# Two-layer conditioned trunk with SSD, stick-breaking and top-k attention branches

A Trainium2 kernel in Tile, and a series of changes to it. Each change is traced through the code, then its result is given.

The kernel runs two layers over 512 tokens of width 1024, held transposed in eight [128, 512] tiles `xt`; each layer normalises and modulates them, feeds an SSD branch, a stick-breaking branch and a top-k masked attention branch, merges the three with gates, and ends in a squared-ReLU MLP. Every large weight product outside `ada` is a list of `Job` objects: `run` loads and splits the next weight piece into float32r high and low parts on the Scalar and Vector engines while `emit_mm` accumulates three matmuls per block into a PSUM bank of `accp`. Branch work lives in generators (`scores`, `topk`, `sbatt`, `dsa`, `ssd`, `fin_ssd`), which `pump` advances a fixed number of yields after each piece and `drain` runs to their end. The order of these Python calls is the order in which tiles of one tag are first written, and Tile derives the semaphores from the reads and writes it sees. SBUF is nearly full: the pools opened before `mk` hold 201.625 KiB per partition and `mk` another 4.5 KiB.

## The kernel

This version passes the check below.

~~~python
import math
from contextlib import ExitStack
import numpy as np
import concourse.bass as bass
import concourse.tile as tile
from concourse import mybir
from concourse._compat import with_exitstack
F32 = mybir.dt.float32
F32R = mybir.dt.float32r
AF = mybir.ActivationFunctionType
ALU = mybir.AluOpType
PSUM = bass.MemoryType.PSUM
DRAM = bass.MemoryType.DRAM
P = 128
T = 512
D = 1024
NK = 8
NTB = 4
DEPTH = 2
EPS = 1e-6
ROPE_THETA = 500000.0
NEG = -1e30
FILL = -3.0e38
TAKEN = -3.2e38
C_Z = 0
C_XBC = 1024
C_DT = 2560
C_SBQ, C_SBK, C_SBV = 2576, 3088, 3600
C_DQ, C_DK = 4112, 4624
C_IQ, C_IK = 4880, 5392
C_G = 5464
M_SH1, M_SC1, M_G1, M_SH2, M_SC2, M_G2 = 0, 8, 16, 24, 32, 40
class Piece:
    __slots__ = ("src", "nk", "k0", "cols", "ms", "job", "first", "last", "H", "L")
class Job:
    def __init__(self, src, nk, cols, ms, rhs, evac, pre=None, bg=(), kbase=0, kstep=4):
        self.src, self.nk, self.cols, self.ms = src, nk, cols, ms
        self.rhs, self.evac, self.pre, self.bg = rhs, evac, pre, bg
        self.kbase, self.kstep = kbase, kstep
        self.ps = None
    def pieces(self):
        out = []
        for k0 in range(0, self.nk, self.kstep):
            p = Piece()
            p.src, p.k0, p.nk = self.src, k0, min(self.kstep, self.nk - k0)
            p.cols, p.ms, p.job = self.cols, self.ms, self
            p.first, p.last = k0 == 0, k0 + self.kstep >= self.nk
            out.append(p)
        return out
@with_exitstack
def tile_trunk(ctx: ExitStack, tc: tile.TileContext, io, out, depth=DEPTH):
    nc = tc.nc
    act, dve, pool, pe, sync = nc.scalar, nc.vector, nc.gpsimd, nc.tensor, nc.sync
    const = ctx.enter_context(tc.tile_pool(name="const", bufs=1))
    lay = ctx.enter_context(tc.tile_pool(name="lay", bufs=2))
    xp = ctx.enter_context(tc.tile_pool(name="xp", bufs=8))
    ap_ = ctx.enter_context(tc.tile_pool(name="ap", bufs=8))
    wp = ctx.enter_context(tc.tile_pool(name="wp", bufs=3))
    pa = ctx.enter_context(tc.tile_pool(name="pa", bufs=16))
    tf = ctx.enter_context(tc.tile_pool(name="tf", bufs=10))
    sm = ctx.enter_context(tc.tile_pool(name="sm", bufs=4))
    yp = ctx.enter_context(tc.tile_pool(name="yp", bufs=2))
    mk = ctx.enter_context(tc.tile_pool(name="mk", bufs=1))
    accp = ctx.enter_context(tc.tile_pool(name="accp", bufs=3, space=PSUM))
    psp = ctx.enter_context(tc.tile_pool(name="psp", bufs=5, space=PSUM))
    drp = ctx.enter_context(tc.tile_pool(name="drp", bufs=2, space=DRAM))
    def tmp():
        return tf.tile([P, T], F32, name="tmp", tag="tmp")
    def hl():
        return (pa.tile([P, T], F32R, name="paH", tag="pa"), pa.tile([P, T], F32R, name="paL", tag="pa"))
    def bank():
        return psp.tile([P, T], F32, name="ps", tag="ps")
    def split(src, H, L):
        act.copy(H, src)
        dve.tensor_sub(L, src, H)
    def mm3(ps, a, b, start, stop):
        pe.matmul(ps, a[0], b[0], start=start, stop=False)
        pe.matmul(ps, a[0], b[1], start=False, stop=False)
        pe.matmul(ps, a[1], b[0], start=False, stop=stop)
    ident = const.tile([P, P], F32, name="ident")
    sync.dma_start(ident, io["k_ident"])
    ones = const.tile([P, P], F32, name="ones")
    dve.memset(ones, 1.0)
    eps = const.tile([P, 1], F32, name="eps")
    dve.memset(eps, EPS)
    cosT = const.tile([P, T], F32, name="cosT")
    sinT = const.tile([P, T], F32, name="sinT")
    selT = const.tile([16, P], F32, name="selT")
    selm = const.tile([16, 8], F32, name="selm")
    causal = const.tile([P, P], F32, name="causal")
    dve.memset(causal, 0.0)
    pool.affine_select(out=causal, in_=causal, pattern=[[-1, P]], compare_op=ALU.is_ge,
                       fill=NEG, base=0, channel_multiplier=1)
    RA = 48 + 8 + 8 + 8 + 12
    RB = 48 + 8 + 8
    vcol = []
    for l in range(depth):
        ra = tmp()[:, :P]
        r0 = 0
        for nm, n in (("ada_b", 48), ("norm1_w", 8), ("norm2_w", 8), ("ssd_norm_w", 8), ("conv_b", 12)):
            sync.dma_start(ra[r0:r0 + n, :], io[nm][l].rearrange("(r c) -> r c", c=P))
            r0 += n
        rb = tmp()[:, :P]
        sync.dma_start(rb[0:48, :], io["conv_w"][l].rearrange("j (r c) -> (j r) c", c=P))
        sync.dma_start(rb[48:56, :], io["c"].rearrange("o (r c) -> (o r) c", c=P))
        sync.dma_start(rb[56:64, :], io["final_norm_w"].rearrange("(r c) -> r c", c=P))
        ps = bank()
        pe.transpose(ps[:, 0:RA], ra[:RA, :], ident[:RA, :RA])
        pe.transpose(ps[:, RA:RA + RB], rb[:RB, :], ident[:RB, :RB])
        v = const.tile([P, RA + RB], F32, name=f"vcol{l}")
        dve.tensor_copy(v, ps[:, 0:RA + RB])
        vcol.append(v)
    sync.dma_start(cosT, io["k_cos"])
    sync.dma_start(sinT, io["k_sin"])
    sync.dma_start(selT, io["k_sel"])
    sync.dma_start(selm, io["k_selm"])
    cc = vcol[0][:, RA + 48:RA + 56]
    cth = const.tile([P, 8], F32, name="cth")
    cs = const.tile([P, 8], F32, name="cs")
    act.activation(cth, cc, AF.Tanh, scale=0.5)
    dve.scalar_tensor_tensor(cs, cth, 1.0, cc, op0=ALU.add, op1=ALU.mult)
    dve.tensor_scalar(cs, cs, 0.5, None, op0=ALU.mult)
    mod = [const.tile([P, 48], F32, name=f"mod{l}") for l in range(depth)]
    def ada(l, units, eng=None):
        wv = io["ada_w"][l].rearrange("(k p) c -> p k c", p=P)
        for i, u in enumerate(units):
            e = eng or dve
            a = tmp()
            for kk in range(4):
                raw = wp.tile([P, 1024], F32, name="raw", tag="raw")
                rv = raw.rearrange("p (k c) -> p k c", k=2)
                sync.dma_start(rv, wv[:, 2 * kk:2 * kk + 2, u * 512:(u + 1) * 512])
                for j in range(2):
                    k = 2 * kk + j
                    if k == 0:
                        act.activation(a, rv[:, j, :], AF.Identity, scale=cs[:, 0:1])
                    else:
                        e.scalar_tensor_tensor(a, rv[:, j, :], cs[:, k:k + 1], a, op0=ALU.mult, op1=ALU.add)
                yield 1
            ps = bank()
            for j in range(4):
                pe.matmul(ps[:, j:j + 1], a[:, j * P:(j + 1) * P], ones[:, 0:1], start=True, stop=True)
            dve.tensor_add(mod[l][:, 4 * u:4 * u + 4], ps[:, 0:4], vcol[l][:, 4 * u:4 * u + 4])
            yield 1
    xin = [None] * 4
    xt = [xp.tile([P, T], F32, name="x", tag="x") for _ in range(NK)]
    x2 = io["x"].rearrange("o t d -> (o t) d")
    for tb in range(NTB):
        xin[tb] = wp.tile([P, 1024], F32, name="xin", tag="wH" if tb % 2 else "wL", bufs=2)
        sync.dma_start(xin[tb], x2[tb * P:(tb + 1) * P, :])
    for _ in ada(0, [2, 3, 0, 1]):
        pass
    for k in range(NK):
        ps = bank()
        for tb in range(NTB):
            pe.transpose(ps[:, tb * P:(tb + 1) * P], xin[tb][:, k * P:(k + 1) * P], ident)
        if k % 2:
            act.copy(xt[k], ps)
        else:
            dve.tensor_copy(xt[k], ps)
    class SumSq:
        def __init__(self):
            self.acc = None
        def add(self, src, eng=None):
            q = tmp()
            act.activation(q, src, AF.Square)
            if self.acc is None:
                self.acc = q
            else:
                (eng or dve).tensor_add(self.acc, self.acc, q)
    def rstd_of(ss, scale):
        ps = bank()
        pe.matmul(ps, ones, ss.acc, start=True, stop=True)
        r = tmp()
        m = tmp()
        q = tmp()
        rs = tf.tile([P, T], F32, name="rstd", tag="rstd", bufs=1)
        act.activation(r, ps, AF.Ln, bias=eps, scale=scale)
        dve.tensor_scalar(m, ps, scale, EPS, op0=ALU.mult, op1=ALU.add)
        act.activation(r, r, AF.Exp, scale=-0.5)
        act.activation(q, r, AF.Square)
        dve.tensor_mul(q, q, m)
        dve.tensor_scalar(q, q, -0.5, 1.5, op0=ALU.mult, op1=ALU.add)
        dve.tensor_mul(rs, r, q)
        return rs
    def modulated(rs, A, sh):
        H, L = [], []
        for k in range(NK):
            u = tmp()
            dve.scalar_tensor_tensor(u, xt[k], A[:, k:k + 1], rs, op0=ALU.mult, op1=ALU.mult)
            h = ap_.tile([P, T], F32R, name="aH", tag="aH")
            lo = ap_.tile([P, T], F32R, name="aL", tag="aL")
            act.activation(h, u, AF.Identity, bias=sh[:, k:k + 1])
            dve.scalar_tensor_tensor(lo, u, sh[:, k:k + 1], h, op0=ALU.add, op1=ALU.subtract)
            H.append(h)
            L.append(lo)
        return H, L
    bgs = {}
    def pump(name, n):
        g = bgs.get(name)
        while g is not None and n > 0:
            try:
                next(g)
            except StopIteration:
                bgs[name] = None
                return
            n -= 1
    def drain(*names):
        for n in names:
            pump(n, 10 ** 9)
    def emit_split(p):
        w = sum(n for _, n in p.cols)
        raw = wp.tile([P, 1024], F32, name="raw", tag="raw")
        rv = raw[:, :p.nk * w].rearrange("p (k c) -> p k c", k=p.nk)
        o = 0
        k0 = p.job.kbase + p.k0
        for ent in p.cols:
            c0, n = ent
            sync.dma_start(rv[:, :, o:o + n], p.src[:, k0:k0 + p.nk, c0:c0 + n])
            o += n
        H = wp.tile([P, 1024], F32R, name="wH", tag="wH", bufs=2)
        L = wp.tile([P, 1024], F32R, name="wL", tag="wL", bufs=2)
        n = p.nk * w
        act.copy(H[:, :n], raw[:, :n])
        dve.tensor_sub(L[:, :n], raw[:, :n], H[:, :n])
        p.H = H[:, :n].rearrange("p (k c) -> p k c", k=p.nk)
        p.L = L[:, :n].rearrange("p (k c) -> p k c", k=p.nk)
    def emit_mm(p):
        j = p.job
        if p.first:
            if j.pre is not None:
                j.pre()
            j.ps = [accp.tile([P, T], F32, name="acc", tag="acc") for _ in j.ms]
        XH, XL = j.rhs()
        for k in range(p.nk):
            kk = p.k0 + k
            for i, (o, m) in enumerate(j.ms):
                a = (p.H[:, k, o:o + m], p.L[:, k, o:o + m])
                mm3(j.ps[i][:m, :], a, (XH[kk], XL[kk]), kk == 0, kk == j.nk - 1)
        if p.last:
            for i in range(len(j.ms)):
                j.evac(i, j.ps[i])
            j.ps = None
    split_done = [0]
    def run(jobs):
        ps = [p for j in jobs for p in j.pieces()]
        for i, p in enumerate(ps):
            if i == 0:
                emit_split(p)
            if i + 1 < len(ps):
                emit_split(ps[i + 1])
            emit_mm(p)
            for name, n in p.job.bg:
                pump(name, n)
    PAIR = [(0, P), (P, P)]
    for l in range(depth):
        V = vcol[l]
        n1, n2, snw = V[:, 48:56], V[:, 56:64], V[:, 64:72]
        w_in = io["w_in"][l].rearrange("(k p) c -> p k c", p=P)
        st = {}
        A1 = lay.tile([P, 8], F32, name="A1")
        A2 = lay.tile([P, 8], F32, name="A2")
        cw = lay.tile([P, 48], F32, name="cw")
        cb = lay.tile([P, 12], F32, name="cb")
        snh = lay.tile([P, 8], F32, name="snh")
        dve.tensor_scalar(cw, V[:, RA:RA + 48], 0.5, None, op0=ALU.mult)
        dve.tensor_scalar(cb, V[:, 72:84], 0.5, None, op0=ALU.mult)
        dve.tensor_scalar(snh, snw, 0.5, None, op0=ALU.mult)
        dve.scalar_tensor_tensor(A1, mod[l][:, M_SC1:M_SC1 + 8], 1.0, n1, op0=ALU.add, op1=ALU.mult)
        dtb = lay.tile([16, 1], F32, name="dtb")
        alog = lay.tile([16, 1], F32, name="alog")
        dsk = lay.tile([16, 1], F32, name="dsk")
        sync.dma_start(dtb, io["dt_bias"][l].rearrange("(h o) -> h o", o=1))
        sync.dma_start(alog, io["a_log"][l].rearrange("(h o) -> h o", o=1))
        sync.dma_start(dsk, io["d_skip"][l].rearrange("(h o) -> h o", o=1))
        na = lay.tile([16, 1], F32, name="na")
        act.activation(na, alog, AF.Exp)
        dve.tensor_scalar(na, na, -1.0, None, op0=ALU.mult)
        dsr = lay.tile([16, 8], F32, name="dsr")
        dve.tensor_scalar(dsr, selm, dsk, None, op0=ALU.mult)
        ps = bank()
        pe.matmul(ps[:, 0:8], selT, dsr, start=True, stop=True)
        dcol = lay.tile([P, 8], F32, name="dcol")
        dve.tensor_copy(dcol, ps[:, 0:8])
        if l == 0:
            ss = SumSq()
            for k in range(NK):
                ss.add(xt[k])
        rs1 = rstd_of(ss, 1.0 / D)
        hH, hL = modulated(rs1, A1, mod[l][:, M_SH1:M_SH1 + 8])
        xd = drp.tile([P, NK, T], F32, name="xd")
        for k in range(NK):
            sync.dma_start(xd[:, k, :], xt[k])
        h_of = lambda: (hH, hL)
        def rope(ps, H, L, scale=None):
            a = tmp()
            b = tmp()
            r = ps.shape[0]
            dve.tensor_mul(a[:r], ps, cosT[:r])
            dve.stream_shuffle(b[:r], ps, [i + 8 if i < 8 else i - 8 if i < 16 else i for i in range(32)])
            pool.tensor_tensor(out=b[:r], in0=b[:r], in1=sinT[:r], op=ALU.mult)
            dve.tensor_add(a[:r], a[:r], b[:r])
            if scale is None:
                act.copy(H[:r], a[:r])
                dve.tensor_sub(L[:r], a[:r], H[:r])
            else:
                act.activation(H[:r], a[:r], AF.Copy, scale=scale)
                dve.scalar_tensor_tensor(L[:r], a[:r], scale, H[:r], op0=ALU.mult, op1=ALU.subtract)
            return a
        iwT = lay.tile([P, 3, 8], F32, name="iwT")
        dtT = lay.tile([P, 4, 16], F32, name="dtT")
        acT = lay.tile([P, 4, 16], F32, name="acT")
        dteT = lay.tile([P, 4, 16], F32, name="dteT")
        cdT = lay.tile([P, 16, 4], F32, name="cdT")
        acd = drp.tile([16, T], F32, name="acd")
        ead = drp.tile([16, T], F32, name="ead")
        def evac_misc(i, ps):
            iH, iL = hl()
            rope(ps[0:64, :], iH, iL)
            act.copy(iH[64:128, :], iH[0:64, :])
            act.copy(iL[64:128, :], iL[0:64, :])
            st["ik"] = (iH, iL)
            s8 = tmp()[:16, :]
            iw = tmp()[:16, :]
            act.activation(s8, ps[96:112, :], AF.Identity, bias=dtb)
            w32 = tmp()
            act.activation(w32[0:32, :], ps[64:96, :], AF.Copy, scale=8.0 ** -0.5)
            pt = bank()
            for tb in range(1, 4):
                pe.transpose(pt[:, (tb - 1) * 8:tb * 8], w32[0:8, tb * P:(tb + 1) * P], ident[:8, :8])
            dve.tensor_copy(iwT, pt[:, 0:24].rearrange("p (a b) -> p a b", a=3))
            e = tmp()[:16, :]
            u = tmp()[:16, :]
            g = tmp()[:16, :]
            act.activation(e, s8, AF.Abs)
            act.activation(e, e, AF.Exp, scale=-1.0)
            dve.tensor_scalar(u, e, 1.0, None, op0=ALU.add)
            act.activation(g, u, AF.Ln)
            dve.tensor_scalar(u, u, -1.0, None, op0=ALU.add)
            dve.tensor_sub(e, e, u)
            act.activation(u, g, AF.Exp, scale=-1.0)
            dve.tensor_mul(e, e, u)
            dve.tensor_add(g, g, e)
            dve.scalar_tensor_tensor(g, s8, 0.0, g, op0=ALU.max, op1=ALU.add)
            dve.tensor_scalar(u, g, na, None, op0=ALU.mult)
            for c in range(4):
                cs_ = slice(c * P, (c + 1) * P)
                dve.tensor_tensor_scan(out=e[:, cs_], data0=ones[:16, :], data1=u[:, cs_], initial=0.0,
                                       op0=ALU.mult, op1=ALU.add)
            act.activation(iw, e, AF.Exp)
            sync.dma_start(acd, e)
            sync.dma_start(ead, iw)
            pt = bank()
            for c in range(4):
                pe.transpose(pt[:, c * 16:c * 16 + 16], g[:, c * P:(c + 1) * P], ident[:16, :16])
                pe.transpose(pt[:, 64 + c * 16:64 + c * 16 + 16], e[:, c * P:(c + 1) * P], ident[:16, :16])
            dve.tensor_copy(dtT, pt[:, 0:64].rearrange("p (a b) -> p a b", a=4))
            dve.tensor_copy(acT, pt[:, 64:128].rearrange("p (a b) -> p a b", a=4))
            dg = tf.tile([16, 16, 4], F32, name="dg", tag="dg", bufs=1)
            dve.tensor_tensor(out=dg, in0=ident[:16, :16].unsqueeze(2).to_broadcast([16, 16, 4]),
                              in1=e.rearrange("p (c i) -> p c i", c=4)[:, :, P - 1].unsqueeze(1).to_broadcast([16, 16, 4]),
                              op=ALU.mult)
            pt = bank()
            pe.matmul(pt[:, 0:64], ones[:16, :], dg.rearrange("p a b -> p (a b)"), start=True, stop=True)
            pv = pt[:, 0:64].rearrange("p (h c) -> p h c", h=16)
            act.activation(cdT, pv, AF.Exp)
            dve.tensor_tensor(out=dteT, in0=pv.rearrange("p h c -> p c h"), in1=acT, op=ALU.subtract)
            act.activation(dteT, dteT, AF.Exp)
            dve.tensor_mul(dteT, dteT, dtT)
        iq = {}
        def evac_iq(j):
            def f(i, ps):
                H, L = hl()
                rope(ps, H, L)
                iq[2 * j + i] = (H, L)
            return f
        sc = [None] + [mk.tile([P, (tb + 1) * P], F32, name=f"sc{tb}") for tb in range(1, 4)]
        def scores():
            ik = st["ik"]
            for tb in range(1, 4):
                w = (tb + 1) * P
                for h in range(8):
                    r = slice((h % 2) * 64, (h % 2) * 64 + 64)
                    q = iq[h // 2]
                    ps = bank()
                    mm3(ps[:, :w], [a[r, tb * P:(tb + 1) * P] for a in q], [a[r, :w] for a in ik], True, True)
                    t = tmp()
                    act.activation(t[:, :w], ps[:, :w], AF.Relu, scale=0.125)
                    wc = iwT[:, tb - 1, h:h + 1]
                    if h == 0:
                        dve.tensor_scalar(sc[tb], t[:, :w], wc, None, op0=ALU.mult)
                    else:
                        dve.scalar_tensor_tensor(sc[tb], t[:, :w], wc, sc[tb], op0=ALU.mult, op1=ALU.add)
                    yield 1
                pool.affine_select(out=sc[tb][:, tb * P:], in_=sc[tb][:, tb * P:], pattern=[[-1, P]],
                                   compare_op=ALU.is_ge, fill=FILL, base=0, channel_multiplier=1)
        def topk():
            for tb in range(1, 4):
                for r in range(16):
                    m8 = sm.tile([P, 8], F32, name="m8", tag="m8")
                    dve.max(out=m8, in_=sc[tb])
                    dve.match_replace(out=sc[tb], in_to_replace=m8, in_values=sc[tb], imm_value=TAKEN)
                    yield 1
                dve.tensor_scalar(sc[tb], sc[tb], TAKEN, NEG, op0=ALU.not_equal, op1=ALU.mult)
        sb = {}
        ysb = yp.tile([P, 4, T], F32R, name="ysbH", tag="yH"), yp.tile([P, 4, T], F32R, name="ysbL", tag="yL")
        def evac_hl(key):
            def f(i, ps):
                H, L = hl()
                split(ps, H, L)
                sb[key[i]] = (H, L)
            return f
        def evac_v(keys, nb=1):
            def f(i, ps):
                v = tmp()
                act.copy(v, ps)
                pt = bank()
                for tb in range(NTB):
                    pe.transpose(pt[:, tb * P:(tb + 1) * P], v[:, tb * P:(tb + 1) * P], ident)
                H, L = hl()
                split(pt, H, L)
                sb[keys[i]] = (H, L)
            return f
        def sbatt(j):
            q, k, v = sb["q", j], sb["k", j], sb["v", j]
            segs = {}
            units = [[(0, 3)], [(1, 3)], [(0, 2), (0, 0)], [(1, 2), (1, 0)], [(0, 1)], [(1, 1)]]
            for un in units:
                ps = bank()
                th = tmp()
                o = 0
                lay_ = []
                for hh, tb in un:
                    w = (tb + 1) * P
                    r = slice(hh * 64, hh * 64 + 64)
                    mm3(ps[:, o:o + w], [a[r, tb * P:(tb + 1) * P] for a in q], [a[r, :w] for a in k], True, True)
                    lay_.append((hh, tb, o, w))
                    o += w
                act.activation(th[:, :o], ps[:, :o], AF.Tanh, scale=0.0625)
                for hh, tb, o_, w in lay_:
                    d = th[:, o_ + w - P:o_ + w]
                    pool.affine_select(out=d, in_=d, pattern=[[-1, P]], compare_op=ALU.is_gt, fill=-1.0,
                                       base=0, channel_multiplier=1)
                nb = tmp()
                dve.tensor_scalar(nb[:, :o], th[:, :o], -0.5, 0.5, op0=ALU.mult, op1=ALU.add)
                inc = tf.tile([P, T + 4], F32, name="inc", tag="inc", bufs=2)
                for n, (hh, tb, o_, w) in enumerate(lay_):
                    io_ = o_ + 2 * n
                    dve.memset(inc[:, io_ + w:io_ + w + 1], 1.0)
                    dve.tensor_tensor_scan(out=inc[:, io_:io_ + w][:, ::-1], data0=nb[:, o_:o_ + w][:, ::-1],
                                           data1=nb[:, o_:o_ + w][:, ::-1], initial=1.0, op0=ALU.mult, op1=ALU.bypass)
                    dve.scalar_tensor_tensor(th[:, o_:o_ + w], th[:, o_:o_ + w], 1.0, inc[:, io_ + 1:io_ + w + 1],
                                             op0=ALU.add, op1=ALU.mult)
                    segs[hh, tb] = th[:, o_:o_ + w]
                yield 1
            po = [None, None]
            vb = [[a.rearrange("p (t d) -> p t d", t=4) for a in v]][0]
            for un in ([(0, 0)], [(1, 0)], [(0, 1), (0, 3)], [(1, 1), (1, 3)], [(0, 2), (1, 2)]):
                ps = bank()
                o = 0
                lay_ = []
                for hh, s in un:
                    for tb in range(s, 4):
                        pe.transpose(ps[:, o + (tb - s) * P:o + (tb - s + 1) * P],
                                     segs[hh, tb][:, s * P:(s + 1) * P], ident)
                    lay_.append((hh, s, o, (4 - s) * P))
                    o += (4 - s) * P
                aH = tf.tile([P, T], F32R, name="atH", tag="atH", bufs=2)
                aL = tf.tile([P, T], F32R, name="atL", tag="atL", bufs=2)
                split(ps, aH, aL)
                for hh, s, o_, w in lay_:
                    if s == 0:
                        po[hh] = bank()
                    mm3(po[hh][:64, s * P:], [a[:, s, hh * 64:hh * 64 + 64] for a in vb],
                        (aH[:, o_:o_ + w], aL[:, o_:o_ + w]), s == 0, s == 2)
                yield 1
            for hh in range(2):
                r = slice(hh * 64, hh * 64 + 64)
                act.activation(ysb[0][r, j, :], po[hh][:64, :], AF.Copy, scale=0.5)
                dve.scalar_tensor_tensor(ysb[1][r, j, :], po[hh][:64, :], 0.5, ysb[0][r, j, :],
                                         op0=ALU.mult, op1=ALU.subtract)
            yield 1
        ydsa = [None, None]
        dq = {}
        def evac_dq(j):
            def f(i, ps):
                H, L = hl()
                rope(ps, H, L, 0.125)
                dq[2 * j + i] = (H, L)
            return f
        def evac_dkv(i, ps):
            if i == 0:
                H, L = hl()
                rope(ps, H, L)
                dq["k"] = (H, L)
            else:
                evac_v([None, ("dv",)])(1, ps)
        def dsa():
            k, v = dq["k"], sb[("dv",)]
            vb = [a.rearrange("p (t d) -> p t d", t=4) for a in v]
            ydsa[0] = yp.tile([P, 4, T], F32R, name="ydH", tag="yH")
            ydsa[1] = yp.tile([P, 4, T], F32R, name="ydL", tag="yL")
            for tb in range(NTB):
                w = (tb + 1) * P
                mask = sc[tb] if tb else causal
                for g in range(2):
                    r = slice(g * 64, g * 64 + 64)
                    pr = []
                    for c in range(4):
                        ps = bank()
                        mm3(ps[:, :w], [a[r, tb * P:(tb + 1) * P] for a in dq[c]], [a[r, :w] for a in k], True, True)
                        t = tmp()
                        mn = sm.tile([P, 2], F32, name="mn", tag="mn", bufs=8)
                        dve.tensor_tensor_reduce(out=t[:, :w], in0=ps[:, :w], in1=mask[:, :w], op0=ALU.add,
                                                 op1=ALU.min, scale=-1.0, scalar=3e38, accum_out=mn[:, 0:1])
                        act.activation(t[:, :w], t[:, :w], AF.Exp, bias=mn[:, 0:1], scale=-1.0,
                                       accum_out=mn[:, 1:2])
                        dve.reciprocal(mn[:, 0:1], mn[:, 1:2])
                        dve.tensor_scalar(t[:, :w], t[:, :w], mn[:, 0:1], None, op0=ALU.mult)
                        pr.append(t)
                        yield 1
                    po = bank()
                    for s in range(tb + 1):
                        ps = bank()
                        for c in range(4):
                            pe.transpose(ps[:, c * P:(c + 1) * P], pr[c][:, s * P:(s + 1) * P], ident)
                        aH = tf.tile([P, T], F32R, name="atH", tag="atH", bufs=2)
                        aL = tf.tile([P, T], F32R, name="atL", tag="atL", bufs=2)
                        split(ps, aH, aL)
                        mm3(po[:64, :], [a[:, s, r] for a in vb], (aH, aL), s == 0, s == tb)
                        yield 1
                    pv = po[:64, :].rearrange("p (a b t) -> p a b t", a=2, b=2)
                    for b in range(2):
                        oH = ydsa[0][b * 64:b * 64 + 64, 2 * g:2 * g + 2, tb * P:(tb + 1) * P]
                        oL = ydsa[1][b * 64:b * 64 + 64, 2 * g:2 * g + 2, tb * P:(tb + 1) * P]
                        act.copy(oH, pv[:, :, b, :])
                        dve.tensor_sub(oL, pv[:, :, b, :], oH)
                    yield 1
        sd = {}
        def conv_silu(ps, ch):
            u = tmp()
            act.activation(u, ps, AF.Identity, scale=cw[:, 36 + ch:37 + ch], bias=cb[:, ch:ch + 1])
            for s in range(1, 4):
                j = 3 - s
                dve.scalar_tensor_tensor(u[:, s:], ps[:, :T - s], cw[:, 12 * j + ch:12 * j + ch + 1], u[:, s:],
                                         op0=ALU.mult, op1=ALU.add)
            th = tmp()
            act.activation(th, u, AF.Tanh)
            dve.scalar_tensor_tensor(u, th, 1.0, u, op0=ALU.add, op1=ALU.mult)
            return u
        def evac_bc(g):
            def f(i, ps):
                u = conv_silu(ps, 8 + 2 * i + g)
                H, L = hl()
                split(u, H, L)
                if i == 0:
                    pt = bank()
                    for c in range(4):
                        pe.transpose(pt[:, c * P:(c + 1) * P], u[:, c * P:(c + 1) * P], ident)
                    bH, bL = hl()
                    split(pt, bH, bL)
                    sd["B", g] = (H, L)
                    sd["Bt", g] = (bH, bL)
                else:
                    sd["C", g] = (H, L)
                    pc = bank()
                    B = sd["B", g]
                    for c in range(4):
                        cs_ = slice(c * P, (c + 1) * P)
                        mm3(pc[:, cs_], [a[:, cs_] for a in B], (H[:, cs_], L[:, cs_]), True, True)
                    cbt = tf.tile([P, T], F32, name="cbt", tag="cbt", bufs=1)
                    act.copy(cbt, pc)
                    sd["CBT", g] = cbt
            return f
        def evac_z(qd):
            def f(i, ps):
                th = tmp()
                act.activation(th, ps, AF.Tanh, scale=0.5)
                dve.scalar_tensor_tensor(th, th, 1.0, ps, op0=ALU.add, op1=ALU.mult)
                sd["z", 2 * qd + i] = th
            return f
        def evac_xs(qd):
            def f(i, ps):
                u = conv_silu(ps, 2 * qd + i)
                sd["xs", 2 * qd + i] = u
            return f
        yz = [None, None]
        sst = {}
        def ssd(qd):
            g = qd // 2
            C, Bt, cbt = sd["C", g], sd["Bt", g], sd["CBT", g]
            xs = [sd["xs", 2 * qd], sd["xs", 2 * qd + 1]]
            if qd == 0:
                yz[0] = yp.tile([P, 4, T], F32, name="yz0", tag="yH")
                yz[1] = yp.tile([P, 4, T], F32, name="yz1", tag="yL")
                sst["ss"] = SumSq()
            xd_ = [hl() for _ in range(2)]
            xe = [hl() for _ in range(2)]
            for cp in range(2):
                pt = bank()
                for ci in range(2):
                    c = 2 * cp + ci
                    for m in range(2):
                        pe.transpose(pt[:, ci * 256 + m * P:ci * 256 + (m + 1) * P], xs[m][:, c * P:(c + 1) * P], ident)
                pv = pt.rearrange("p (c h d) -> p c h d", c=2, h=4)
                for dst, sc_ in ((xd_[cp], dtT), (xe[cp], dteT)):
                    t = tmp()
                    tv = t.rearrange("p (c h d) -> p c h d", c=2, h=4)
                    for ci in range(2):
                        s2 = sc_[:, 2 * cp + ci, 4 * qd:4 * qd + 4].unsqueeze(2).to_broadcast([P, 4, 64])
                        dve.tensor_tensor(out=tv[:, ci], in0=pv[:, ci], in1=s2, op=ALU.mult)
                    split(t, dst[0], dst[1])
                    yield 1
            prev = []
            fp = None
            for c in range(3):
                pst = bank()
                o = (c % 2) * 256
                mm3(pst[:, 0:256], [a[:, c * P:(c + 1) * P] for a in Bt], [a[:, o:o + 256] for a in xe[c // 2]], True, True)
                if c == 0:
                    f_ = tmp()[:, :256]
                    dve.tensor_copy(f_, pst[:, 0:256])
                else:
                    f_ = tmp()[:, :256]
                    dcy = cdT[:, 4 * qd:4 * qd + 4, c].unsqueeze(2).to_broadcast([P, 4, 64])
                    dve.tensor_tensor(out=f_.rearrange("p (h d) -> p h d", h=4),
                                      in0=fp.rearrange("p (h d) -> p h d", h=4), in1=dcy, op=ALU.mult)
                    dve.tensor_add(f_, f_, pst[:, 0:256])
                fp = f_
                H = sm.tile([P, 256], F32R, name="pvH", tag="pvH", bufs=3)
                L = sm.tile([P, 256], F32R, name="pvL", tag="pvL", bufs=3)
                split(f_, H, L)
                prev.append((H, L))
                yield 1
            for m in range(2):
                ch = 2 * qd + m
                acb = tf.tile([P, 2, T], F32, name="acb", tag="acb", bufs=1)
                eac = tmp()
                for hh in range(2):
                    h = 2 * ch + hh
                    nc.scalar.dma_start(acb[:, hh, :], acd[h:h + 1, :].broadcast_to([P, T]))
                    nc.scalar.dma_start(eac[hh * 64:hh * 64 + 64, :], ead[h:h + 1, :].broadcast_to([64, T]))
                poff = bank()
                for c in range(1, 4):
                    cs_ = slice(c * P, (c + 1) * P)
                    mm3(poff[:, cs_], [a[:, m * P:(m + 1) * P] for a in prev[c - 1]], [a[:, cs_] for a in C], True, True)
                y = tmp()
                act.activation(y, xs[m], AF.Identity, scale=dcol[:, ch:ch + 1])
                dve.tensor_mul(eac[:, P:], eac[:, P:], poff[:, P:])
                dve.tensor_add(y[:, P:], y[:, P:], eac[:, P:])
                yield 1
                for hh in range(2):
                    h = 2 * ch + hh
                    e = tmp()
                    acj = acT[:, :, h].unsqueeze(2).to_broadcast([P, 4, P])
                    ev = e.rearrange("p (c i) -> p c i", c=4)
                    dve.tensor_tensor(out=ev, in0=acb[:, hh, :].rearrange("p (c i) -> p c i", c=4), in1=acj,
                                      op=ALU.subtract)
                    pool.affine_select(out=ev, in_=ev, pattern=[[0, 4], [1, P]], compare_op=ALU.is_ge, fill=NEG,
                                       base=0, channel_multiplier=-1)
                    act.activation(e, e, AF.Exp)
                    dve.tensor_mul(e, e, cbt)
                    M = (tf.tile([P, T], F32R, name="atH", tag="atH", bufs=2),
                         tf.tile([P, T], F32R, name="atL", tag="atL", bufs=2))
                    split(e, M[0], M[1])
                    pd = bank()
                    for c in range(4):
                        cs_ = slice(c * P, (c + 1) * P)
                        o = (c % 2) * 256 + (2 * m + hh) * 64
                        mm3(pd[:64, cs_], [a[:, o:o + 64] for a in xd_[c // 2]], [a[:, cs_] for a in M], True, True)
                    r = slice(hh * 64, hh * 64 + 64)
                    dve.tensor_add(y[r, :], y[r, :], pd[:64, :])
                    yield 1
                yo = yz[ch // 4][:, ch % 4, :]
                dve.tensor_mul(yo, y, sd["z", ch])
                sst["ss"].add(yo)
                yield 1
        mg = {}
        tgs = {}
        def gate_job(b, mp, bg):
            def evac(i, ps):
                t = tf.tile([P, T], F32, name="tg", tag="tg", bufs=2)
                act.activation(t, ps, AF.Tanh, scale=0.5)
                tgs[b, 2 * mp + i] = t
            return Job(w_in, 8, [(C_G + b * D + mp * 256, 256)], PAIR, h_of, evac, bg=bg)
        w_bs = io["w_br_ssd"][l].rearrange("(k p) c -> p k c", p=P)
        w_bb = io["w_br_sb"][l].rearrange("(k p) c -> p k c", p=P)
        w_bd = io["w_br_dsa"][l].rearrange("(k p) c -> p k c", p=P)
        w_o = io["w_out"][l].rearrange("(k p) c -> p k c", p=P)
        def br_sb(mp, bg):
            def evac(i, ps):
                m = 2 * mp + i
                mg[m] = xp.tile([P, T], F32, name="mg", tag="x")
                dve.scalar_tensor_tensor(mg[m], tgs[1, m], 1.0, ps, op0=ALU.add, op1=ALU.mult)
            return Job(w_bb, 4, [(mp * 256, 256)], PAIR,
                       lambda: ([ysb[0][:, k, :] for k in range(4)], [ysb[1][:, k, :] for k in range(4)]), evac, bg=bg)
        def br_dsa(mp, bg):
            def evac(i, ps):
                m = 2 * mp + i
                t = tmp()
                dve.scalar_tensor_tensor(t, tgs[2, m], 1.0, ps, op0=ALU.add, op1=ALU.mult)
                dve.tensor_add(mg[m], mg[m], t)
            return Job(w_bd, 4, [(mp * 256, 256)], PAIR,
                       lambda: ([ydsa[0][:, k, :] for k in range(4)], [ydsa[1][:, k, :] for k in range(4)]), evac, bg=bg)
        yf = []
        mH, mL = [], []
        def fin_ssd():
            drain(("ssd", 3))
            st["rs"] = rstd_of(sst["ss"], 0.25 / D)
            yield 1
            for ch in range(8):
                H, L = hl()
                src = yz[ch // 4][:, ch % 4, :]
                act.activation(H, src, AF.Identity, scale=snh[:, ch:ch + 1])
                dve.scalar_tensor_tensor(L, src, snh[:, ch:ch + 1], H, op0=ALU.mult, op1=ALU.subtract)
                yf.append((H, L))
                yield 1
        def br_ssd(mp, bg, pre=None):
            def evac(i, ps):
                m = 2 * mp + i
                t = tmp()
                dve.scalar_tensor_tensor(t, tgs[0, m], 1.0, ps, op0=ALU.add, op1=ALU.mult)
                dve.tensor_mul(t, t, st["rs"])
                dve.tensor_add(t, t, mg[m])
                h = ap_.tile([P, T], F32R, name="aH", tag="aH")
                lo = ap_.tile([P, T], F32R, name="aL", tag="aL")
                act.activation(h, t, AF.Copy, scale=0.5)
                dve.scalar_tensor_tensor(lo, t, 0.5, h, op0=ALU.mult, op1=ALU.subtract)
                mH.append(h)
                mL.append(lo)
            return Job(w_bs, 8, [(mp * 256, 256)], PAIR,
                       lambda: ([a[0] for a in yf], [a[1] for a in yf]), evac, bg=bg, pre=pre)
        ss2 = SumSq()
        def out_job(mp, bg, pre=None):
            def evac(i, ps):
                m = 2 * mp + i
                dve.scalar_tensor_tensor(xt[m], ps, mod[l][:, M_G1 + m:M_G1 + m + 1], xt[m], op0=ALU.mult, op1=ALU.add)
                ss2.add(xt[m])
            return Job(w_o, 8, [(mp * 256, 256)], PAIR, lambda: (mH, mL), evac, bg=bg, pre=pre)
        def reload_x():
            for k in range(NK):
                xt[k] = xp.tile([P, T], F32, name="x", tag="x")
                sync.dma_start(xt[k], xd[:, k, :])
        bgs["scores"] = scores()
        bgs["topk"] = topk()
        for j in range(4):
            bgs["sb", j] = sbatt(j)
        bgs["dsa"] = dsa()
        for j in range(4):
            bgs["ssd", j] = ssd(j)
        bgs["fin"] = fin_ssd()
        if l == 0:
            bgs["ada0"] = ada(0, [4, 5, 8, 9, 6, 7, 10, 11], dve)
        else:
            bgs["ada0"] = None
        jobs = []
        misc = Job(w_in, 8, [(C_IK, 96), (C_DT, 16)], [(0, 112)], h_of, evac_misc, kstep=8)
        jobs.append(misc)
        for j in range(2):
            jobs.append(Job(w_in, 8, [(C_IQ + 256 * j, 256)], PAIR, h_of, evac_iq(j)))
        def qk_job(j, **kw):
            return Job(w_in, 8, [(C_SBQ + P * j, P), (C_SBK + P * j, P)], PAIR, h_of,
                       evac_hl([("q", j), ("k", j)]), **kw)
        def v_job(j, **kw):
            return Job(w_in, 8, [(C_SBV + P * j, 256)], PAIR, h_of, evac_v([("v", j), ("v", j + 1)]), **kw)
        jobs.append(v_job(0, bg=[("scores", 8)]))
        jobs.append(qk_job(0, bg=[("scores", 8), ("topk", 3)]))
        jobs.append(qk_job(1, bg=[(("sb", 0), 3), ("topk", 3)], pre=lambda: drain("scores")))
        jobs.append(v_job(2, bg=[(("sb", 0), 3), ("topk", 3)]))
        jobs.append(qk_job(2, bg=[(("sb", 1), 3), ("topk", 3)], pre=lambda: drain(("sb", 0))))
        jobs.append(qk_job(3, bg=[(("sb", 1), 3), (("sb", 2), 1), ("topk", 3)]))
        def dq_job(j, **kw):
            return Job(w_in, 8, [(C_DQ + P * j, 64), (C_DQ + 256 + P * j, 64),
                                 (C_DQ + P * j + 64, 64), (C_DQ + 256 + P * j + 64, 64)], PAIR, h_of, evac_dq(j), **kw)
        b_sb = [(("sb", 2), 3), (("sb", 3), 2), ("topk", 4)]
        jobs.append(Job(w_in, 8, [(C_DK, 256)], PAIR, h_of, evac_dkv, bg=b_sb, pre=lambda: drain(("sb", 1))))
        jobs.append(dq_job(0, bg=b_sb, pre=lambda: drain(("sb", 2))))
        jobs.append(dq_job(1, bg=b_sb, pre=lambda: drain(("sb", 3))))
        for mp in range(4):
            bgd = [("topk", 6), ("dsa", 5)]
            jobs.append(gate_job(1, mp, bgd))
            jobs.append(br_sb(mp, bgd))
        def bc_job(g, **kw):
            return Job(w_in, 8, [(C_XBC + D + g * P, P), (C_XBC + D + 256 + g * P, P)], PAIR, h_of, evac_bc(g), **kw)
        def xs_job(qd, **kw):
            return Job(w_in, 8, [(C_XBC + qd * 256, 256)], PAIR, h_of, evac_xs(qd), **kw)
        def z_job(qd, **kw):
            return Job(w_in, 8, [(C_Z + qd * 256, 256)], PAIR, h_of, evac_z(qd), **kw)
        for qd in range(4):
            def pre(qd=qd):
                drain("topk")
                drain("dsa")
                if qd:
                    drain(("ssd", qd - 1))
            prev_bg = [(("ssd", qd - 1), 5)] if qd else [("dsa", 5)]
            if qd % 2 == 0:
                jobs.append(bc_job(qd // 2, bg=prev_bg, pre=pre))
                jobs.append(xs_job(qd, bg=prev_bg))
            else:
                jobs.append(xs_job(qd, bg=prev_bg, pre=pre))
            jobs.append(z_job(qd, bg=prev_bg))
            jobs.append(gate_job(2, qd, [(("ssd", qd), 3)]))
            jobs.append(br_dsa(qd, [(("ssd", qd), 3)]))
        for mp in range(4):
            jobs.append(gate_job(0, mp, [(("ssd", 3), 5), ("fin", 2)] if mp < 2 else [("fin", 3)]))
            if mp == 0:
                jobs[-1].pre = None
            jobs.append(br_ssd(mp, [("ada0", 4)], pre=(lambda: drain(("ssd", 3), "fin")) if mp == 0 else None))
        for mp in range(4):
            jobs.append(out_job(mp, [("ada0", 4)], pre=reload_x if mp == 0 else None))
        run(jobs)
        drain("ada0")
        dve.scalar_tensor_tensor(A2, mod[l][:, M_SC2:M_SC2 + 8], 1.0, n2, op0=ALU.add, op1=ALU.mult)
        rs2 = rstd_of(ss2, 1.0 / D)
        h2 = modulated(rs2, A2, mod[l][:, M_SH2:M_SH2 + 8])
        w_up = io["w_up"][l].rearrange("(k p) c -> p k c", p=P)
        w_dn = io["w_down"][l].rearrange("(k p) c -> p k c", p=P)
        if l + 1 < depth:
            bgs["ada1"] = ada(l + 1, [2, 3, 0, 1, 4, 5, 8, 9, 6, 7, 10, 11], dve)
        else:
            bgs["ada1"] = None
        jobs = []
        ss = SumSq()
        for qt in range(4):
            u = {}
            def evac_up(mp, u=u):
                def f(i, ps):
                    m = 2 * mp + i
                    if m % 4 == 0:
                        u["H", m // 4] = yp.tile([P, 4, T], F32R, name="uH", tag="yH")
                        u["L", m // 4] = yp.tile([P, 4, T], F32R, name="uL", tag="yL")
                    r = tmp()
                    act.activation(r, ps, AF.Relu)
                    act.activation(r, r, AF.Square)
                    split(r, u["H", m // 4][:, m % 4, :], u["L", m // 4][:, m % 4, :])
                return f
            for mp in range(4):
                jobs.append(Job(w_up, 8, [(qt * D + mp * 256, 256)], PAIR, lambda: h2, evac_up(mp), bg=[("ada1", 2)]))
            for mp in range(4):
                def evac_dn(i, ps, mp=mp, qt=qt):
                    m = 2 * mp + i
                    dve.scalar_tensor_tensor(xt[m], ps, mod[l][:, M_G2 + m:M_G2 + m + 1], xt[m], op0=ALU.mult, op1=ALU.add)
                    if qt == 3:
                        ss.add(xt[m])
                jobs.append(Job(w_dn, 8, [(mp * 256, 256)], PAIR,
                                lambda u=u: ([u["H", k // 4][:, k % 4, :] for k in range(8)],
                                             [u["L", k // 4][:, k % 4, :] for k in range(8)]),
                                evac_dn, bg=[("ada1", 2)], kbase=8 * qt))
        run(jobs)
        drain("ada1")
    rsf = rstd_of(ss, 1.0 / D)
    fn = vcol[0][:, RA + 56:RA + 64]
    o2 = out.rearrange("o t d -> (o t) d")
    ys = []
    for k in range(NK):
        y = tmp()
        dve.scalar_tensor_tensor(y, xt[k], fn[:, k:k + 1], rsf, op0=ALU.mult, op1=ALU.mult)
        ys.append(y)
    for tb in range(NTB):
        o = wp.tile([P, 1024], F32, name="o", tag="raw")
        for hf in range(2):
            ps = bank()
            for k in range(4):
                pe.transpose(ps[:, k * P:(k + 1) * P], ys[4 * hf + k][:, tb * P:(tb + 1) * P], ident)
            if hf:
                act.copy(o[:, hf * T:(hf + 1) * T], ps)
            else:
                dve.tensor_copy(o[:, hf * T:(hf + 1) * T], ps)
        sync.dma_start(o2[tb * P:(tb + 1) * P, :], o)
def shape_constants():
    half = 8
    inv = np.exp(np.arange(half, dtype=np.float32) * np.float32(-2.0 * math.log(ROPE_THETA) / 16))
    ang = np.arange(T, dtype=np.float32)[None, :] * inv[:, None].astype(np.float32)
    cos, sin = np.cos(ang).astype(np.float32), np.sin(ang).astype(np.float32)
    k_cos = np.ones((P, T), np.float32)
    k_sin = np.zeros((P, T), np.float32)
    for r in (0, 64):
        k_cos[r:r + 8] = cos
        k_cos[r + 8:r + 16] = cos
        k_sin[r:r + 8] = -sin
        k_sin[r + 8:r + 16] = sin
    k_sel = np.zeros((16, P), np.float32)
    k_selm = np.zeros((16, 8), np.float32)
    for h in range(16):
        k_sel[h, (h % 2) * 64:(h % 2) * 64 + 64] = 1.0
        k_selm[h, h // 2] = 1.0
    return {"k_ident": np.eye(P, dtype=np.float32), "k_cos": k_cos, "k_sin": k_sin, "k_sel": k_sel,
            "k_selm": k_selm}
_INS = ["x", "c", "norm1_w", "ada_w", "ada_b", "w_in", "conv_w", "conv_b", "dt_bias", "a_log", "d_skip",
        "ssd_norm_w", "w_br_ssd", "w_br_sb", "w_br_dsa", "w_out", "norm2_w", "w_up", "w_down", "final_norm_w"]
def kernel(**inputs):
    import concourse.bacc as _bacc
    from concourse.bass_utils import run_bass_kernel_spmd as _run
    nc = _bacc.Bacc("TRN2", target_bir_lowering=False, num_devices=1)
    arrays, io = {}, {}
    given = {n: np.ascontiguousarray(inputs[n]) for n in _INS}
    given.update(shape_constants())
    for name, a in given.items():
        arrays[f"in_{name}_dram"] = a
        io[name] = nc.dram_tensor(f"in_{name}_dram", a.shape, mybir.dt.from_np(a.dtype), kind="ExternalInput").ap()
    out = nc.dram_tensor("out_0_dram", (1, T, D), F32, kind="ExternalOutput").ap()
    with tile.TileContext(nc) as tc:
        tile_trunk(tc, io, out)
    r = _run(nc, [arrays], core_ids=[0])
    return r.results[0]["out_0_dram"]
~~~

## The check

Each version is built for the chip and then run in the instruction-level simulator with its race detector on. The run must end, and the outputs must be finite and agree with the reference within bounds. A version can fail by a data race (a PSUM bank conflict among them), a semaphore race, a deadlock, NaN or inf, wrong values, a read of memory that it has not written, or a refusal by the build. The simulator fills memory that was never written with NaN and refuses most reads of bytes that still belong to an earlier tile. Tile gives a tile its slot at its first write; tiles of one tag take their slots in the order in which the code first writes them, while other ready work may be reordered; a deadlock over slots is found when the kernel is built.

## Change 1, to the kernel above

This one passes the check and is taken as given; some later changes start from it.

~~~diff
--- before.py
+++ after.py
@@ -48,7 +48,7 @@
             out.append(p)
         return out
 @with_exitstack
-def tile_trunk(ctx: ExitStack, tc: tile.TileContext, io, out, depth=DEPTH):
+def tile_trunk(ctx: ExitStack, tc: tile.TileContext, io, out, dbg=None, depth=DEPTH):
     nc = tc.nc
     act, dve, pool, pe, sync = nc.scalar, nc.vector, nc.gpsimd, nc.tensor, nc.sync
     const = ctx.enter_context(tc.tile_pool(name="const", bufs=1))
@@ -64,6 +64,16 @@
     accp = ctx.enter_context(tc.tile_pool(name="accp", bufs=3, space=PSUM))
     psp = ctx.enter_context(tc.tile_pool(name="psp", bufs=5, space=PSUM))
     drp = ctx.enter_context(tc.tile_pool(name="drp", bufs=2, space=DRAM))
+    def dump(name, ap):
+        if dbg is not None and name in dbg:
+            sync.dma_start(dbg[name], ap)
+    def dump_hl(name, H, L):
+        if dbg is not None and name in dbg:
+            t = tmp()
+            dve.tensor_add(t, H, L)
+            sync.dma_start(dbg[name], t)
+    def t2(pool_, tag, dt=F32, n=T, name=None, bufs=None):
+        return pool_.tile([P, n], dt, name=name or tag, tag=tag, bufs=bufs)
     def tmp():
         return tf.tile([P, T], F32, name="tmp", tag="tmp")
     def hl():
@@ -394,6 +404,7 @@
                     yield 1
                 pool.affine_select(out=sc[tb][:, tb * P:], in_=sc[tb][:, tb * P:], pattern=[[-1, P]],
                                    compare_op=ALU.is_ge, fill=FILL, base=0, channel_multiplier=1)
+                dump(f"sc{tb}_{l}", sc[tb])
         def topk():
             for tb in range(1, 4):
                 for r in range(16):
@@ -554,6 +565,7 @@
                 H, L = hl()
                 split(u, H, L)
                 if i == 0:
+                    dump(f"B{g}_{l}", u)
                     pt = bank()
                     for c in range(4):
                         pe.transpose(pt[:, c * P:(c + 1) * P], u[:, c * P:(c + 1) * P], ident)
@@ -583,6 +595,7 @@
             def f(i, ps):
                 u = conv_silu(ps, 2 * qd + i)
                 sd["xs", 2 * qd + i] = u
+                dump(f"xs{2 * qd + i}_{l}", u)
             return f
         yz = [None, None]
         sst = {}
~~~

## Change 2, on top of change 1

This one passes the check and is taken as given; a later change starts from it.

~~~diff
--- before.py
+++ after.py
@@ -298,6 +298,8 @@
                 ss.add(xt[k])
         rs1 = rstd_of(ss, 1.0 / D)
         hH, hL = modulated(rs1, A1, mod[l][:, M_SH1:M_SH1 + 8])
+        for k in range(NK):
+            dump_hl(f"h_{k}", hH[k], hL[k])
         xd = drp.tile([P, NK, T], F32, name="xd")
         for k in range(NK):
             sync.dma_start(xd[:, k, :], xt[k])
@@ -360,6 +362,8 @@
             act.activation(iw, e, AF.Exp)
             sync.dma_start(acd, e)
             sync.dma_start(ead, iw)
+            dump(f"dt{l}", g)
+            dump(f"ac{l}", e)
             pt = bank()
             for c in range(4):
                 pe.transpose(pt[:, c * 16:c * 16 + 16], g[:, c * P:(c + 1) * P], ident[:16, :16])
@@ -413,6 +417,7 @@
                     dve.match_replace(out=sc[tb], in_to_replace=m8, in_values=sc[tb], imm_value=TAKEN)
                     yield 1
                 dve.tensor_scalar(sc[tb], sc[tb], TAKEN, NEG, op0=ALU.not_equal, op1=ALU.mult)
+                dump(f"mask{tb}_{l}", sc[tb])
         sb = {}
         ysb = yp.tile([P, 4, T], F32R, name="ysbH", tag="yH"), yp.tile([P, 4, T], F32R, name="ysbL", tag="yL")
         def evac_hl(key):
@@ -490,6 +495,7 @@
                 act.activation(ysb[0][r, j, :], po[hh][:64, :], AF.Copy, scale=0.5)
                 dve.scalar_tensor_tensor(ysb[1][r, j, :], po[hh][:64, :], 0.5, ysb[0][r, j, :],
                                          op0=ALU.mult, op1=ALU.subtract)
+            dump_hl(f"ysb_{j}", ysb[0][:, j, :], ysb[1][:, j, :])
             yield 1
         ydsa = [None, None]
         dq = {}
@@ -547,6 +553,8 @@
                         act.copy(oH, pv[:, :, b, :])
                         dve.tensor_sub(oL, pv[:, :, b, :], oH)
                     yield 1
+            for j in range(4):
+                dump_hl(f"ydsa_{j}", ydsa[0][:, j, :], ydsa[1][:, j, :])
         sd = {}
         def conv_silu(ps, ch):
             u = tmp()
@@ -727,6 +735,11 @@
                 act.activation(H, src, AF.Identity, scale=snh[:, ch:ch + 1])
                 dve.scalar_tensor_tensor(L, src, snh[:, ch:ch + 1], H, op0=ALU.mult, op1=ALU.subtract)
                 yf.append((H, L))
+                if dbg is not None and f"yssd_{ch}" in dbg:
+                    t = tmp()
+                    dve.tensor_add(t, H, L)
+                    dve.tensor_mul(t, t, st["rs"])
+                    dump(f"yssd_{ch}", t)
                 yield 1
         def br_ssd(mp, bg, pre=None):
             def evac(i, ps):
@@ -823,6 +836,9 @@
             jobs.append(out_job(mp, [("ada0", 4)], pre=reload_x if mp == 0 else None))
         run(jobs)
         drain("ada0")
+        if dbg is not None:
+            for k in range(NK):
+                dump(f"xmid{l}_{k}", xt[k])
         dve.scalar_tensor_tensor(A2, mod[l][:, M_SC2:M_SC2 + 8], 1.0, n2, op0=ALU.add, op1=ALU.mult)
         rs2 = rstd_of(ss2, 1.0 / D)
         h2 = modulated(rs2, A2, mod[l][:, M_SH2:M_SH2 + 8])
~~~

## Change 3, on top of change 2

~~~diff
--- before.py
+++ after.py
@@ -134,7 +134,7 @@
     def ada(l, units, eng=None):
         wv = io["ada_w"][l].rearrange("(k p) c -> p k c", p=P)
         for i, u in enumerate(units):
-            e = eng or dve
+            e = eng or (dve, pool)[i % 2]
             a = tmp()
             for kk in range(4):
                 raw = wp.tile([P, 1024], F32, name="raw", tag="raw")
@@ -184,7 +184,7 @@
         r = tmp()
         m = tmp()
         q = tmp()
-        rs = tf.tile([P, T], F32, name="rstd", tag="rstd", bufs=1)
+        rs = tf.tile([P, T], F32, name="rstd", tag="rstd", bufs=2)
         act.activation(r, ps, AF.Ln, bias=eps, scale=scale)
         dve.tensor_scalar(m, ps, scale, EPS, op0=ALU.mult, op1=ALU.add)
         act.activation(r, r, AF.Exp, scale=-0.5)
@@ -310,7 +310,7 @@
             r = ps.shape[0]
             dve.tensor_mul(a[:r], ps, cosT[:r])
             dve.stream_shuffle(b[:r], ps, [i + 8 if i < 8 else i - 8 if i < 16 else i for i in range(32)])
-            pool.tensor_tensor(out=b[:r], in0=b[:r], in1=sinT[:r], op=ALU.mult)
+            pool.scalar_tensor_tensor(b[:r], b[:r], 1.0, sinT[:r], op0=ALU.mult, op1=ALU.mult)
             dve.tensor_add(a[:r], a[:r], b[:r])
             if scale is None:
                 act.copy(H[:r], a[:r])
~~~

The change alternates dve and pool in ada when no engine is given, gives the rstd tag two buffers, and rewrites the pool multiply in rope as scalar_tensor_tensor. Two things are to be checked: whether scalar_tensor_tensor is an instruction the build accepts on pool with the operands used in ada and rope, and whether SBUF has room for the second rstd slot.

`for _ in ada(0, [2, 3, 0, 1]):` passes no `eng`, so `e = eng or (dve, pool)[i % 2]` is dve for unit 2 and pool for unit 3. Inside a unit k = 0 goes to `act.activation`, and k = 1 is `e.scalar_tensor_tensor(a, rv[:, j, :], cs[:, k:k + 1], a, op0=ALU.mult, op1=ALU.add)`. That instruction exists on the Vector engine only, so unit 3 asks GpSimd for one it does not have. `rope` asks for it again; the immediate 1.0 changes the scalar, not the instruction.

`rs` holds 512 fp32, so `bufs=2` adds 2 KiB. The nine SBUF pools opened before `mk` then take 203.625 KiB of the 208 KiB that the Trainium skill's page "SBUF — State Buffer" leaves usable. At most 4.375 KiB remain, and the `sc` tiles of `mk` need 4.5. This is a second fault, but `rs` and `sc` are requested only after that `ada` call, and a pool's size is known only once its tiles are. The build stops first at unit 3 in `ada`.

Verdict: the build refuses it.

Result: the version was refused by the build.

~~~text
ValueError: I-192: Engine Pool is invalid for TensorScalarPtr instruction. Must be DVE. A scalar_tensor_tensor runs only on the Vector engine (DVE), and the compiler refuses the program. Use nc.vector.scalar_tensor_tensor
  line 932, in kernel: tile_trunk(tc, io, out)
  line 161, in tile_trunk: for _ in ada(0, [2, 3, 0, 1]):
  line 148, in ada: e.scalar_tensor_tensor(a, rv[:, j, :], cs[:, k:k + 1], a, op0=ALU.mult, op1=ALU.add)
~~~

## Change 4, to the kernel above

~~~diff
--- before.py
+++ after.py
@@ -48,7 +48,7 @@
             out.append(p)
         return out
 @with_exitstack
-def tile_trunk(ctx: ExitStack, tc: tile.TileContext, io, out, depth=DEPTH):
+def tile_trunk(ctx: ExitStack, tc: tile.TileContext, io, out, dbg=None, depth=DEPTH):
     nc = tc.nc
     act, dve, pool, pe, sync = nc.scalar, nc.vector, nc.gpsimd, nc.tensor, nc.sync
     const = ctx.enter_context(tc.tile_pool(name="const", bufs=1))
@@ -57,13 +57,18 @@
     ap_ = ctx.enter_context(tc.tile_pool(name="ap", bufs=8))
     wp = ctx.enter_context(tc.tile_pool(name="wp", bufs=3))
     pa = ctx.enter_context(tc.tile_pool(name="pa", bufs=16))
-    tf = ctx.enter_context(tc.tile_pool(name="tf", bufs=10))
+    tf = ctx.enter_context(tc.tile_pool(name="tf", bufs=12))
     sm = ctx.enter_context(tc.tile_pool(name="sm", bufs=4))
     yp = ctx.enter_context(tc.tile_pool(name="yp", bufs=2))
     mk = ctx.enter_context(tc.tile_pool(name="mk", bufs=1))
     accp = ctx.enter_context(tc.tile_pool(name="accp", bufs=3, space=PSUM))
     psp = ctx.enter_context(tc.tile_pool(name="psp", bufs=5, space=PSUM))
     drp = ctx.enter_context(tc.tile_pool(name="drp", bufs=2, space=DRAM))
+    def dump(name, ap):
+        if dbg is not None and name in dbg:
+            sync.dma_start(dbg[name], ap)
+    def t2(pool_, tag, dt=F32, n=T, name=None, bufs=None):
+        return pool_.tile([P, n], dt, name=name or tag, tag=tag, bufs=bufs)
     def tmp():
         return tf.tile([P, T], F32, name="tmp", tag="tmp")
     def hl():
~~~

The change adds a dbg parameter with the helpers dump and t2, neither of which is called, and raises the default buffer count of pool tf from 10 to 12. Two things are to be checked: whether all pools together still fit a partition of SBUF with two more tmp slots, and whether tile_trunk(tc, io, out) still binds depth to DEPTH.

`tmp()` asks for `[P, T]` F32, 512 × 4 bytes = 2 KiB per partition, and gives no `bufs` of its own, so the tag grows from 20 to 24 KiB. The other tags of `tf` set their own counts: rstd 2, dg 0.25, inc 4.0625, atH 4, atL 4, acb 4, tg 4 and cbt 2 KiB. `tf` comes to 48.3125 KiB.

With tiles padded to 32 bytes, the other pools opened before `mk` are const 7.6875, lay 3.25, xp 16, ap 32, wp 28, pa 32, sm 6.375 and yp 32 KiB. Together with `tf` that is 205.625 KiB. The Trainium skill's page "SBUF — State Buffer" leaves 224 − 16 = 208 KiB usable, so at most 2.375 KiB remain. The `sc` tiles of `mk` have 256, 384 and 512 fp32 columns, 4.5 KiB, and do not fit.

`tile_trunk(tc, io, out)` fills `tc`, `io` and `out` by position; `dbg` stays None and `depth` stays `DEPTH`, so the binding holds. The build has no place for `mk`.

Verdict: the build refuses it.

Result: the version was refused by the build.

~~~text
ValueError: Not enough space for pool "mk" with 4.5 kb per partition, max_allocated=0 in MemoryType.SB. There was 2.21875 kb per partition left
  Pool allocated at kernel.py:63
  line 908, in kernel: tile_trunk(tc, io, out)
~~~

## Change 5, to the kernel above

~~~diff
--- before.py
+++ after.py
@@ -124,7 +124,7 @@
     def ada(l, units, eng=None):
         wv = io["ada_w"][l].rearrange("(k p) c -> p k c", p=P)
         for i, u in enumerate(units):
-            e = eng or dve
+            e = eng or (dve, pool)[i % 2]
             a = tmp()
             for kk in range(4):
                 raw = wp.tile([P, 1024], F32, name="raw", tag="raw")
@@ -174,7 +174,7 @@
         r = tmp()
         m = tmp()
         q = tmp()
-        rs = tf.tile([P, T], F32, name="rstd", tag="rstd", bufs=1)
+        rs = tf.tile([P, T], F32, name="rstd", tag="rstd", bufs=2)
         act.activation(r, ps, AF.Ln, bias=eps, scale=scale)
         dve.tensor_scalar(m, ps, scale, EPS, op0=ALU.mult, op1=ALU.add)
         act.activation(r, r, AF.Exp, scale=-0.5)
~~~

The change lets ada alternate between dve and pool when no engine is passed, and gives the rstd tag two buffers instead of one. Two things are to be checked: whether the build accepts scalar_tensor_tensor on pool with the per-partition scalar cs[:, k:k + 1], and whether SBUF has room for the second rstd slot beside the other pools.

`ada` is first exhausted by `for _ in ada(0, [2, 3, 0, 1]):`, which leaves `eng` None. The index `i` counts units, so unit 2 has i = 0 and takes dve, and unit 3 has i = 1 and takes pool. For k = 0 the code calls `act.activation`; from k = 1 it calls `e.scalar_tensor_tensor(a, rv[:, j, :], cs[:, k:k + 1], a, op0=ALU.mult, op1=ALU.add)`. This operation belongs to the Vector engine alone, whatever its scalar is. The k = 1 step of unit 3 therefore names an engine that cannot execute it.

A `[P, T]` F32 tile is 2 KiB, so the second rstd slot takes `tf` from 44.3125 to 46.3125 KiB and the nine pools opened before `mk` to 203.625 KiB. Of 208 usable KiB at most 4.375 are left, and `sc1`, `sc2` and `sc3` need 1 + 1.5 + 2 = 4.5. That is a second fault. `rstd_of` and the `sc` tiles come in the layer loop, after this `ada` call, and pools are sized from all their tiles. The instruction in `ada` is refused first.

Verdict: the build refuses it.

Result: the version was refused by the build.

~~~text
ValueError: I-192: Engine Pool is invalid for TensorScalarPtr instruction. Must be DVE. A scalar_tensor_tensor runs only on the Vector engine (DVE), and the compiler refuses the program. Use nc.vector.scalar_tensor_tensor
  line 903, in kernel: tile_trunk(tc, io, out)
  line 151, in tile_trunk: for _ in ada(0, [2, 3, 0, 1]):
  line 138, in ada: e.scalar_tensor_tensor(a, rv[:, j, :], cs[:, k:k + 1], a, op0=ALU.mult, op1=ALU.add)
~~~

## Change 6, on top of change 1

~~~diff
--- before.py
+++ after.py
@@ -67,11 +67,6 @@
     def dump(name, ap):
         if dbg is not None and name in dbg:
             sync.dma_start(dbg[name], ap)
-    def dump_hl(name, H, L):
-        if dbg is not None and name in dbg:
-            t = tmp()
-            dve.tensor_add(t, H, L)
-            sync.dma_start(dbg[name], t)
     def t2(pool_, tag, dt=F32, n=T, name=None, bufs=None):
         return pool_.tile([P, n], dt, name=name or tag, tag=tag, bufs=bufs)
     def tmp():
@@ -134,7 +129,7 @@
     def ada(l, units, eng=None):
         wv = io["ada_w"][l].rearrange("(k p) c -> p k c", p=P)
         for i, u in enumerate(units):
-            e = eng or dve
+            e = eng or (dve, pool)[i % 2]
             a = tmp()
             for kk in range(4):
                 raw = wp.tile([P, 1024], F32, name="raw", tag="raw")
@@ -184,7 +179,7 @@
         r = tmp()
         m = tmp()
         q = tmp()
-        rs = tf.tile([P, T], F32, name="rstd", tag="rstd", bufs=1)
+        rs = tf.tile([P, T], F32, name="rstd", tag="rstd", bufs=2)
         act.activation(r, ps, AF.Ln, bias=eps, scale=scale)
         dve.tensor_scalar(m, ps, scale, EPS, op0=ALU.mult, op1=ALU.add)
         act.activation(r, r, AF.Exp, scale=-0.5)
@@ -308,7 +303,7 @@
             r = ps.shape[0]
             dve.tensor_mul(a[:r], ps, cosT[:r])
             dve.stream_shuffle(b[:r], ps, [i + 8 if i < 8 else i - 8 if i < 16 else i for i in range(32)])
-            pool.tensor_tensor(out=b[:r], in0=b[:r], in1=sinT[:r], op=ALU.mult)
+            pool.scalar_tensor_tensor(b[:r], b[:r], 1.0, sinT[:r], op0=ALU.mult, op1=ALU.mult)
             dve.tensor_add(a[:r], a[:r], b[:r])
             if scale is None:
                 act.copy(H[:r], a[:r])
@@ -360,6 +355,8 @@
             act.activation(iw, e, AF.Exp)
             sync.dma_start(acd, e)
             sync.dma_start(ead, iw)
+            dump(f"dt{l}", g)
+            dump(f"ac{l}", e)
             pt = bank()
             for c in range(4):
                 pe.transpose(pt[:, c * 16:c * 16 + 16], g[:, c * P:(c + 1) * P], ident[:16, :16])
@@ -413,6 +410,7 @@
                     dve.match_replace(out=sc[tb], in_to_replace=m8, in_values=sc[tb], imm_value=TAKEN)
                     yield 1
                 dve.tensor_scalar(sc[tb], sc[tb], TAKEN, NEG, op0=ALU.not_equal, op1=ALU.mult)
+                dump(f"mask{tb}_{l}", sc[tb])
         sb = {}
         ysb = yp.tile([P, 4, T], F32R, name="ysbH", tag="yH"), yp.tile([P, 4, T], F32R, name="ysbL", tag="yL")
         def evac_hl(key):
@@ -718,7 +716,6 @@
         yf = []
         mH, mL = [], []
         def fin_ssd():
-            drain(("ssd", 3))
             st["rs"] = rstd_of(sst["ss"], 0.25 / D)
             yield 1
             for ch in range(8):
@@ -823,6 +820,9 @@
             jobs.append(out_job(mp, [("ada0", 4)], pre=reload_x if mp == 0 else None))
         run(jobs)
         drain("ada0")
+        if dbg is not None:
+            for k in range(NK):
+                dump(f"xmid{l}_{k}", xt[k])
         dve.scalar_tensor_tensor(A2, mod[l][:, M_SC2:M_SC2 + 8], 1.0, n2, op0=ALU.add, op1=ALU.mult)
         rs2 = rstd_of(ss2, 1.0 / D)
         h2 = modulated(rs2, A2, mod[l][:, M_SH2:M_SH2 + 8])
~~~

The change drops dump_hl, alternates engines in ada, doubles rstd's buffers, moves rope's pool multiply to scalar_tensor_tensor, adds dumps, and removes drain(("ssd", 3)) from fin_ssd. Two things are to be checked: whether pool accepts scalar_tensor_tensor as ada and rope issue it, and whether sst["ss"] covers all eight chunks of yz when fin_ssd calls rstd_of.

With no `eng`, the call `ada(0, [2, 3, 0, 1])` takes pool at i = 1, and from k = 1 that unit issues `e.scalar_tensor_tensor` there. Only the Vector engine has this instruction. `rope` repeats the fault, later, from `evac_misc`.

`ssd(3)` yields 15 times: 4 for `xd_` and `xe`, 3 for the states, 4 for each `m`. `sst["ss"].add(yo)` for chunk 7 lies between yields 14 and 15. With qd = 3, `gate_job(2, qd, [(("ssd", qd), 3)])` has two pieces and `br_dsa` one, so 9 steps are pumped. The first piece of `gate_job(0, mp, ...)` pumps 5 more, to yield 14, and then `("fin", 2)` starts `fin_ssd`, which calls `rstd_of` on seven of eight chunks. That is a second fault, of wrong values.

The second rstd slot is a third: at most 4.375 KiB remain for the 4.5 KiB of `mk`. Values matter only in a run, and pools are sized after their tiles are requested; `ada` is traced before the layer loop, so the build stops there.

Verdict: the build refuses it.

Result: the version was refused by the build.

~~~text
ValueError: I-192: Engine Pool is invalid for TensorScalarPtr instruction. Must be DVE. A scalar_tensor_tensor runs only on the Vector engine (DVE), and the compiler refuses the program. Use nc.vector.scalar_tensor_tensor
  line 916, in kernel: tile_trunk(tc, io, out)
  line 156, in tile_trunk: for _ in ada(0, [2, 3, 0, 1]):
  line 143, in ada: e.scalar_tensor_tensor(a, rv[:, j, :], cs[:, k:k + 1], a, op0=ALU.mult, op1=ALU.add)
~~~

## Change 7, to the kernel above

~~~diff
--- before.py
+++ after.py
@@ -627,8 +627,8 @@
                                       in0=fp.rearrange("p (h d) -> p h d", h=4), in1=dcy, op=ALU.mult)
                     dve.tensor_add(f_, f_, pst[:, 0:256])
                 fp = f_
-                H = sm.tile([P, 256], F32R, name="pvH", tag="pvH", bufs=3)
-                L = sm.tile([P, 256], F32R, name="pvL", tag="pvL", bufs=3)
+                H = sm.tile([P, 256], F32R, name="pvH", tag="pvH", bufs=4)
+                L = sm.tile([P, 256], F32R, name="pvL", tag="pvL", bufs=4)
                 split(f_, H, L)
                 prev.append((H, L))
                 yield 1
@@ -645,7 +645,7 @@
                     cs_ = slice(c * P, (c + 1) * P)
                     mm3(poff[:, cs_], [a[:, m * P:(m + 1) * P] for a in prev[c - 1]], [a[:, cs_] for a in C], True, True)
                 y = tmp()
-                act.activation(y, xs[m], AF.Identity, scale=dcol[:, ch:ch + 1])
+                act.activation(y, xs[m], AF.Copy, scale=dcol[:, ch:ch + 1]) if False else act.activation(y, xs[m], AF.Identity, scale=dcol[:, ch:ch + 1])
                 dve.tensor_mul(eac[:, P:], eac[:, P:], poff[:, P:])
                 dve.tensor_add(y[:, P:], y[:, P:], eac[:, P:])
                 yield 1
@@ -679,7 +679,7 @@
         tgs = {}
         def gate_job(b, mp, bg):
             def evac(i, ps):
-                t = tf.tile([P, T], F32, name="tg", tag="tg", bufs=2)
+                t = tf.tile([P, T], F32, name="tg", tag="tg", bufs=4)
                 act.activation(t, ps, AF.Tanh, scale=0.5)
                 tgs[b, 2 * mp + i] = t
             return Job(w_in, 8, [(C_G + b * D + mp * 256, 256)], PAIR, h_of, evac, bg=bg)
@@ -705,7 +705,6 @@
         yf = []
         mH, mL = [], []
         def fin_ssd():
-            drain(("ssd", 3))
             st["rs"] = rstd_of(sst["ss"], 0.25 / D)
             yield 1
             for ch in range(8):
~~~

The change raises the buffer counts of pvH, pvL and tg to four, wraps an activation in a constant conditional, and removes drain(("ssd", 3)) from fin_ssd. Two things are to be checked: whether the added pvH, pvL and tg slots fit in SBUF, and whether ssd(3) has added its last chunk to sst["ss"] before fin_ssd passes it to rstd_of.

A pvH or pvL slot is 256 × 4 bytes = 1 KiB, so one more of each takes `sm` from 6.375 to 8.375 KiB. A tg slot is 2 KiB, and two more take `tf` from 44.3125 to 48.3125. The other pools opened before `mk` are const 7.6875, lay 3.25, xp 16, ap 32, wp 28, pa 32 and yp 32 KiB, so all nine come to 207.625. The Trainium skill's page "SBUF — State Buffer" leaves 208 KiB usable; at most 0.375 remain, and the three `sc` tiles of `mk` need 4.5.

`ssd(3)` adds chunk 7 between its yields 14 and 15. Three pieces pump 3 steps each, and the first piece of `gate_job(0, mp, ...)` pumps 5: 14. `("fin", 2)` then starts `fin_ssd`, and `rstd_of(sst["ss"], 0.25 / D)` sums seven chunks of eight. That second fault gives wrong values, which only a run can show.

The `if False` expression emits only its `AF.Identity` arm. The build ends earlier, with no room for `mk`.

Verdict: the build refuses it.

Result: the version was refused by the build.

~~~text
ValueError: Not enough space for pool "mk" with 4.5 kb per partition, max_allocated=0 in MemoryType.SB. There was 0.21875 kb per partition left
  Pool allocated at kernel.py:63
  line 902, in kernel: tile_trunk(tc, io, out)
~~~
